# A change to a kernel

A Trainium2 kernel in raw Bass. Each change is traced through the code before it is run; then its result is given, and at the end why.

## The inputs

From the reference program:

~~~python
D_MODEL = 1024
BATCH = 1
SEQ = 512
DEPTH = 2
CHUNK = 64
HEAD_DIM = 64
NORM_EPS = 1e-6
D_RWKV = D_MODEL // 2
N_RWKV_HEADS = D_RWKV // HEAD_DIM
D_CONV = D_MODEL // 2
CONV_WIDTH = 31
LORA_DECAY = 64
LORA_ICLR = 64
LORA_GATE = 128
GN_EPS = 1e-5 * HEAD_DIM
CONV_LN_EPS = 1e-5
COLS_RWKV = 3 * D_RWKV + LORA_DECAY + LORA_ICLR + LORA_GATE
COLS_A = COLS_RWKV + 2 * D_CONV
N_FOX_HEADS = D_MODEL // HEAD_DIM
D_FOX = N_FOX_HEADS * HEAD_DIM
COLS_C = 4 * D_FOX + N_FOX_HEADS
Q_BLOCK = 128
D_FF = 2816
N_A_LAYERS = (DEPTH + 1) // 2
N_C_LAYERS = DEPTH // 2
GRID_W = 64
ROPE_THETA = 10000.0
EPS = 1e-6
MLA_HEADS = 6
MLA_NOPE = 64
MLA_ROPE = 32
MLA_V = 64
MLA_Q_RANK = 256
MLA_KV_RANK = 128
GQA_HEADS = 6
GQA_KV_HEADS = 2
GQA_DIM = 64
GMLP_GROUPS = 4
GMLP_DIM = 64
GMLP_CHUNK = 128
W_A = MLA_HEADS * MLA_V
W_B = GQA_HEADS * GQA_DIM
W_C = GMLP_GROUPS * GMLP_DIM
D_MIX = W_A + W_B + W_C
D_IN = 1568
MEM_TOKENS = 256
MEM_HEADS = 4
MEM_DIM = 128
CONV_W = 3
def setup_inputs(seed=0):
    out = dict(first_inputs(seed))
    for name, value in second_inputs(seed + 1).items():
        if name != "x":
            out[name + "_2"] = value
    return out
def setup_inputs(seed=0):
    import zlib
    import numpy as np
    out = dict(_drawn_inputs(seed))
    spreads = {}
    factors = {'a_lnx_g': 5.072,
     'c_q_norm_g': 7.198,
     'c_k_norm_g': 7.938,
     'mla_q_norm_2': 8.0,
     'gqa_q_norm_2': 8.0,
     'gqa_k_norm_2': 8.0,
     'gmlp_v_norm_2': 5.163,
     'gmlp_b_s_2': 5.412,
     'mem_x_norm_2': 8.0,
     'mem_kv_norm_2': 8.0,
     'ffn_conv_b_2': 8.0}
    for name, (base, spread) in spreads.items():
        noise = np.random.default_rng([zlib.crc32(name.encode()), seed]).standard_normal(out[name].shape)
        drawn = base * np.exp(spread * noise) if base else spread * noise
        out[name] = __import__('jax').numpy.asarray(drawn.astype(out[name].dtype))
    for name, factor in factors.items():
        out[name] = (out[name] * factor).astype(out[name].dtype)
    return out
~~~

## The kernel

This version passes the check below. Parts that the changes do not touch are left out, as marked.

~~~python
from contextlib import ExitStack
import numpy as np
import concourse.bass as bass
from concourse import mybir
ALU = mybir.AluOpType
ACT = mybir.ActivationFunctionType
AX = mybir.AxisListType
F32 = mybir.dt.float32
F32R = mybir.dt.float32r
P128 = 128
T = 512
TT = T // P128
# ... lines 13 to 15 left out
FT = FF // P128
# ... lines 17 to 55 left out
def build(nc, dram, out, phases, final=True):
    ctx = ExitStack()
    with ctx:
# ... lines 59 to 65 left out
        X = sb("X", [128, DT, T])
        HS = sb("HS", [128, 2 * DT, T])
        H, SC = HS[:, 0:DT, :], HS[:, DT:2 * DT, :]
        place["H"], place["SC"] = place["HS"], place["HS"] + 4 * DT * T
        HID = sb("HID", [128, FT, T])
# ... lines 71 to 73 left out
        WK = sb("WK", [128, 38, T])
        RS = sb("RS", [128, 2, T])
        VEC = sb("VEC", [128, NVEC])
        VH = sb("VH", [128, 96])
        OMU = sb("OMU", [128, 18])
        CON = sb("CON", [128, NCON])
        ST = sb("ST", [128, 3, 64])
        AS = sb("AS", [128, 4, 8])
        NRM = sb("NRM", [128, 2, TT])
        PST = sb("PST", [128, 2, TT])
        PS = ctx.enter_context(nc.psum_tensor("PS", [128, 8, 512], F32))
# ... lines 85 to 88 left out
        def S(name):
            if name not in sems:
                sems[name] = ctx.enter_context(nc.semaphore(name))
            return sems[name]
        def vec(name, i, n=1):
            o = VEC_OFF[name]
            return VEC[:, o + i:o + i + n] if isinstance(i, int) else VEC[:, bass.ds(i + o, n)]
        def con(name):
            return CON[:, CON_OFF[name]:CON_OFF[name] + dict(CON_SPEC)[name]]
        ident, ones, blk = con("ident"), con("ones"), con("blk")
# ... lines 99 to 103 left out
        for kind, idx in phases:
# ... lines 105 to 129 left out
        def panels(eng, where, body, start=0, count=None):
# ... lines 131 to 159 left out
        def split_lo(dve, slot, half, m):
            dve.wait_ge(S("w_hi"), m + 1)
            nc.vector.tensor_tensor(WLO[:, slot, :], RAW[:, slot, :], WHI[:, slot, :].bitcast(F32), ALU.subtract).then_inc(S("w_lo"), 1)
        def ahead(split, eng, p, s_):
            if isinstance(p.N, int) and p.N + s_ + 2 >= NT:
                return
            split(eng, p.nslot(s_), p.nhalf(s_) + 1, p.N + (s_ + 2))
# ... lines 167 to 171 left out
        def feature_hi(pe, p, s_, hi, ks, first, i=0, n=T, fresh=None):
# ... lines 173 to 187 left out
        def feature_piece(pe, p, s_, hi, lo, ks, first, last, i=0, n=T, fresh=None):
# ... lines 189 to 260 left out
        def token_piece(pe, p, s_, hi, lo, ks, cols, first, last, tiles=TT):
# ... lines 262 to 326 left out
        def early(pos):
            return pos > 0 and plan[pos - 1][0] in ("mixb", "mem", "ffnc")
        def late(pos):
# ... lines 330 to 386 left out
        def out_product(pe, kind, p, hi, lo, fresh, between=None):
# ... lines 388 to 446 left out
        def joint_act(act, pos):
            act.wait_ge(S("joint_done"), joints[pos] + 1)
            nc.scalar.activation(joint_kept, PS[:, joint_bank(pos), :], ACT.Copy).then_inc(S("joint_copied"), 1)
        def mem_pool(pool):
            pool.wait_ge(S("piece_done"), 2 * FT)
            pool.dma_start(mem_raw, dram["m_mem"]).then_inc(S("mem_loaded"), 16)
# ... lines 453 to 461 left out
        def mem_act(act, where, d):
            if d == 1:
                act.wait_ge(S("mem_loaded"), 16)
                nc.scalar.activation(mem_squares, mem_raw, ACT.Square).then_inc(S("mem_squares"), 1)
            if d == 4:
                act.wait_ge(S("mem_sum"), 1)
                nc.scalar.activation(mem_root, PS[:, mem_sum_bank(where), 0:MEM], ACT.Sqrt, bias=eps[:, 0:1], scale=1.0 / D).then_inc(S("mem_root"), 1)
        def mem_dve(dve, d):
            if d == 2:
                dve.wait_ge(S("mem_squares"), 1)
                for i, w in enumerate((4, 2, 1)):
                    if i:
                        dve.wait_ge(S("mem_tree"), i)
                    nc.vector.tensor_tensor(mem_squares[:, 0:w, :], mem_squares[:, 0:w, :], mem_squares[:, w:2 * w, :], ALU.add).then_inc(S("mem_tree"), 1)
            if d == 5:
                dve.wait_ge(S("mem_root"), 1)
                nc.vector.reciprocal(mem_recip, mem_root).then_inc(S("mem_recip"), 1)
# ... lines 479 to 507 left out
        def post_act(act, kind, where, m, pos, gain):
            n = len(out_pieces(kind))
            for d in range(DT):
# ... lines 511 to 517 left out
                if d < DT - 1:
                    nc.scalar.activation(F[:, d, :], bank(p.slot), ACT.Copy, scale=gain(d)).then_inc(S("panel_out"), 1)
# ... lines 520 to 523 left out
            nc.scalar.activation(PST[:, 0, :], PS[:, 4 * p.slot + 1, 0:T:128], ACT.Sqrt, bias=eps[:, 0:1], scale=1.0 / D).then_inc(S("post_root"), 1)
            nc.scalar.activation(F[:, DT - 1, :], bank(p.slot), ACT.Copy, scale=gain(DT - 1)).then_inc(S("panel_out"), 1)
        def post_dve(dve, kind, where, m):
# ... lines 527 to 537 left out
            nc.vector.reciprocal(PST[:, 1, :], PST[:, 0, :]).then_inc(S("post_recip"), 1)
            ahead(split_lo, dve, p, last)
            dve.wait_ge(S("post_spread"), m + 1)
            def add(k):
                dve.wait_ge(S("post_scaled"), DT * m + k + 1)
                nc.vector.tensor_tensor(X[:, k, :], X[:, k, :], F[:, k, :], ALU.add).then_inc(S("x_post"), 1)
# ... lines 544 to 569 left out
        def res_dve(dve, kind, where, after):
            for d in range(DT):
# ... lines 572 to 575 left out
                nc.vector.tensor_tensor(X[:, d, :], X[:, d, :], bank(p.slot), ALU.add).then_inc(S("panel_out"), 1)
# ... lines 577 to 579 left out
        def parts_act(act, made, at, n, hi0):
            for k in range(n):
                made(act, k)
                nc.scalar.activation(WK_R[:, hi0 + k, :], H[:, k, :], ACT.Copy).then_inc(S("mix_hi"), 1)
        def parts_dve(dve, at, n, hi0):
            for k in range(n):
                dve.wait_ge(S("mix_hi"), at + k + 1)
# ... lines 587 to 604 left out
        def ffn_act(act, n, b):
            apart = late(b["norm"])
            def one(p):
# ... lines 608 to 622 left out
                nc.scalar.activation(at_tile(WK_R, 8, p.e), at_tile(HID, 0, p.e), ACT.Copy).then_inc(S("hidden_hi"), 1)
# ... lines 624 to 644 left out
                nc.vector.tensor_tensor(up, bank(p.slot, 1), RS[:, 1, :], ALU.mult).then_inc(S("panel_out"), 1)
# ... lines 646 to 662 left out
        env = dict(nc=nc, S=S, X=X, H=H, HS=HS, SC=SC, HID=HID, WK=WK, WK_R=WK_R, SC_R=SC_R, H_LO=H_LO, HID_LO=HID_LO, XHI=XHI, RS=RS, VEC=VEC, VH=VH, OMU=OMU,
                   CON=CON, ST=ST, AS=AS, PS=PS, vec=vec, con=con, ident=ident, ones=ones, blk=blk, flat=flat,
                   panels=panels, load_pieces=load_pieces, pe_bank=pe_bank, bank=bank, eps=eps, dram=dram, group=group,
# ... lines 666 to 679 left out
        def _(sp):
            sp.dma_start(VEC[:], dram["vec"]).then_inc(S("vec_loaded"), 16)
            for i in range(DT // 2):
                sp.dma_start(X[:, 2 * i:2 * i + 2, :], dram["x"][:, 2 * i:2 * i + 2, :]).then_inc(S(f"x_loaded{i}"), 16)
# ... lines 684 to 696 left out
            else:
# ... lines 698 to 700 left out
                sp.dma_start(out, X[:]).then_inc(S("stored"), 16)
# ... lines 702 to 735 left out
        def _(dve):
            dve.wait_ge(S("vec_loaded"), 16)
            nc.vector.tensor_scalar(VH[:], vec("ng", 0, 96), 0.5, None, ALU.mult).then_inc(S("half_gains"), 1)
            nc.vector.tensor_scalar(OMU[:, 0:14], vec("mu", 0, 14), -1.0, 1.0, ALU.mult, ALU.add).then_inc(S("one_minus"), 1)
            nc.vector.tensor_scalar(OMU[:, 14:18], vec("k_a", 0, 4), -1.0, 1.0, ALU.mult, ALU.add).then_inc(S("one_minus"), 1)
# ... lines 741 to 799 left out
        self.P0, self.N0, self.e, self.P, self.N, self.half = P0, N0, e, P, N, half
# ... lines 801 to 807 left out
class Steps:
    def __init__(self, eng, sem, at=0):
        self.eng, self.sem, self.n = eng, sem, at
# ... lines 811 to 816 left out
        self.eng.wait_ge(self.sem, self.n)
def memory_attention(env, spec):
    S, PS, AS, nc, ident = env["S"], env["PS"], env["AS"], env["nc"], env["ident"]
    heads, n = spec["heads"], spec["keys"]
    N = heads * TT
# ... lines 822 to 840 stand in the diff
            pe.wait_ge(S("at_copied"), U + 1)
            if t == 0 and h >= 2:
                pe.wait_ge(S("mix_lo"), at + h - 1)
            for b in range(n // 128):
# ... lines 845 to 894 stand in the diff
    N = pairs * TT
    def unit(u):
        return u // TT, u % TT, keys(u % TT)
    def stat(i, U, n=2, j=0):
        o = 2 * (U % 4) + j
        return AS[:, i, o:o + n]
    SCORES, TURNED = spec.get("banks", ((2, 0), 4))
# ... lines 902 to 904 left out
    def scores(pe, U0, u):
        g, t, n = unit(u)
        U = U0 + u
        if u >= 2:
            pe.wait_ge(S("at_exp"), U - 1)
        products = spec["products"](g, t, n)
        for k, pair in enumerate(products):
            for i, (q, k_) in enumerate(pair):
                mm = pe.matmul(PS[:, score_banks(u).start + i, 0:n], q, k_, start=(k == 0), stop=(k == len(products) - 1))
        mm.then_inc(S("at_scores"), 1)
    def top(dve, U0, u):
        g, t, n = unit(u)
        U, banks = U0 + u, score_banks(u)
        dve.wait_ge(S("at_scores"), U + 1)
        if spec.get("causal") is not None:
            o = PS[:, banks, n - 128:n]
            nc.vector.tensor_tensor(o, o, spec["causal"].unsqueeze(1).to_broadcast([128, 2, 128]), ALU.add).then_inc(S("at_masked"), 1)
            dve.wait_ge(S("at_masked"), u + 1)
        nc.vector.reduce_max(stat(1, U), PS[:, banks, 0:n], AX.X, negate=True).then_inc(S("at_max"), 1)
    def exponential(act, U0, u):
        g, t, n = unit(u)
        U = U0 + u
        act.wait_ge(S("at_max"), U + 1)
        if u >= 4:
            act.wait_ge(S("at_turned"), U - 3)
        for i in range(2):
            e = nc.scalar.activation(spec["P"](u % 4, i)[:, 0:n], PS[:, score_banks(u).start + i, 0:n], ACT.Exp, bias=stat(1, U, 1, i),
                                     accum_out=stat(2, U, 1, i))
        e.then_inc(S("at_exp"), 1)
    def normalised(dve, U0, w):
        g, t, n = unit(w)
        dve.wait_ge(S("at_exp"), U0 + w + 1)
        nc.vector.reciprocal(stat(3, U0 + w), stat(2, U0 + w)).then_inc(S("at_recip"), 1)
        dve.wait_ge(S("at_recip"), U0 + w + 1)
        for i in range(2):
            p = spec["P"](w % 4, i)[:, 0:n]
            o = nc.vector.tensor_scalar(p, p, stat(3, U0 + w, 1, i), None, ALU.mult)
        o.then_inc(S("at_norm"), 1)
    def pe(pe, U0, norm0, out0, free=None, beside=None, released=None, begun=0):
        def turn(u):
            g, t, n = unit(u)
            U = U0 + u
            if u == 0 and free:
                pe.wait_ge(S("panel_out"), free)
            pe.wait_ge(S("at_norm"), norm0 + u + 1)
            if u >= 1:
                pe.wait_ge(S("at_copied"), U)
            for i in range(2):
                for b in range(n // 128):
                    mm = pe.transpose(PS[:, TURNED + i, 128 * b:128 * b + 128], spec["P"](u % 4, i)[:, 128 * b:128 * b + 128], ident)
            mm.then_inc(S("at_turned"), 1)
        def pv(u):
            g, t, n = unit(u)
            U = U0 + u
            pe.wait_ge(S("at_copied"), U + 1)
            if t == 0 and g >= 2:
                pe.wait_ge(S("at_out"), out0 + TT * (g - 1))
            if t == 0 and released:
                released(g)
            for b in range(n // 128):
                for i in range(2):
                    mm = pe.matmul(PS[64 * i:64 * i + 64, 6 + g % 2, 128 * t:128 * t + 128], spec["v"](g, i, b),
                                   spec["PT"](u % 2, i)[:, 128 * b:128 * b + 128],
                                   start=(t == 0 and b == 0), stop=(t == TT - 1 and b == n // 128 - 1))
            mm.then_inc(S("at_pv"), 1)
        for u in range(begun, N + 4):
            if u < N:
                scores(pe, U0, u)
            if 0 <= u - 3 < N:
                turn(u - 3)
            if 0 <= u - 4 < N:
                pv(u - 4)
            if beside:
                beside(u)
    def act(act, U0, out, beside=None, begun=0):
        for u in range(begun, N + 6):
            if 0 <= u - 3 < N:
                w = u - 3
                g, t, n = unit(w)
                act.wait_ge(S("at_turned"), U0 + w + 1)
                if w >= 2:
                    act.wait_ge(S("at_pv"), U0 + w - 1)
                nc.scalar.activation(spec["PT2"](w % 2)[:, :, 0:n], PS[:, TURNED:TURNED + 2, 0:n], ACT.Copy).then_inc(S("at_copied"), 1)
            if u < N:
                exponential(act, U0, u)
            if u >= 5 and (u - 5) % TT == TT - 1:
# ... lines 991 to 1001 stand in the diff
                dve.wait_ge(S("at_pv"), U0 + TT * (g + 1))
                if ready:
                    ready(g)
                spec["out"](g, PS[:, 6 + g % 2, :]).then_inc(S("at_out"), TT)
            if u >= 6 and (u - 6) % TT == TT - 1:
                if late:
                    late((u - 6) // TT)
            if beside:
                beside(u)
    return dict(pe=pe, act=act, dve=dve, n=N, scores=scores, top=top, exponential=exponential, normalised=normalised)
def turning(env, name, nf, src, rows=None, banks=(7, 3)):
    S, PS, ident = env["S"], env["PS"], env["ident"]
    rows = rows or (lambda f: 128)
    T_ = 4
    def pe(pe, at):
        for f in range(nf):
            if f >= 2:
                pe.wait_ge(S(name + "_placed"), at + f - 1)
            for t in range(T_):
                mm = pe.transpose(PS[0:rows(f), banks[f % 2], 128 * t:128 * t + 128], src(f, t), ident)
            mm.then_inc(S(name + "_turned"), 1)
    def reader(eng, at, put):
        for f in range(nf):
            eng.wait_ge(S(name + "_turned"), at + f + 1)
            put(f, PS[0:rows(f), banks[f % 2], :]).then_inc(S(name + "_placed"), 1)
    return pe, reader
def make_ffnc(env):
    S, PS, HID, SC, H, vec, nc = (env[k] for k in ("S", "PS", "HID", "SC", "H", "vec", "nc"))
    bank, panels = env["bank"], env["panels"]
# ... lines 1031 to 1035 left out
    def pe(pe, idx, n, b):
        g = env["group"](b, "ffnc", 0)
        panels(pe, g, lambda p: env["first_tiles"](pe, p, b["norm"], 2), 0, 1)
        panels(pe, g, lambda p: env["two_tiles"](pe, p), 1)
# ... lines 1040 to 1043 left out
    def act(act, idx, n, b):
        WK_R = env["WK_R"]
        def one(p, first=False, last=False):
            e = p.e
            for part in range(2):
                if part == 1 or first:
                    env["ahead"](env["split_hi"], act, p, part)
                if part == 0 and first:
                    env["norm_copy"](act, b["norm"], b["P"])
                if part == 0:
                    act.wait_ge(S("cgate_scaled"), e + (FT * n + 1))
                else:
                    act.wait_ge(S("panel_out"), p.P + 1)
                nc.scalar.activation(SC[:, 4 * p.slot + part, :], SC[:, 4 * p.slot + 2 + part, :], ACT.Identity,
                                     bias=vec("fcb", idx * 2 * FT + part * FT + e),
                                     scale=vec("fcw", (idx * 3 + 1) * 2 * FT + part * FT + e)).then_inc(S("centre_tap"), 1)
            act.wait_ge(S("conv_step"), e * 4 + (STEPS * n + 2))
            nc.scalar.activation(SC[:, 4 * p.slot, :], SC[:, 4 * p.slot, :], ACT.Silu).then_inc(S("csilu_done"), 1)
            if not last:
                env["ahead"](env["split_hi"], act, p, 2)
            act.wait_ge(S("hidden_made"), e + (FT * b["hidden"] + 1))
            nc.scalar.activation(at_tile(WK_R, 8, e), at_tile(HID, 0, e), ACT.Copy).then_inc(S("hidden_hi"), 1)
        ends_apart(act, env["group"](b, "ffnc", 0), one)
    def dve(dve, idx, n, b):
        WK_R, HID_LO = env["WK_R"], env["HID_LO"]
        def one(p, first=False, last=False):
            e = p.e
            for part in range(2):
                if part == 1 or first:
                    env["ahead"](env["split_lo"], dve, p, part)
                if part == 0 and first:
                    dve.wait_ge(S("norm_rs"), b["norm"] + 1)
                y, z = SC[:, 4 * p.slot + part, :], SC[:, 4 * p.slot + 2 + part, :]
                dve.wait_ge(S("piece_done"), p.N + (part + 1))
                scaled = nc.vector.tensor_tensor(z, bank(p.slot, part), env["RS"][:, 1, :], ALU.mult)
                if part == 0:
                    scaled.then_inc(S("cgate_scaled"), 1)
                    dve.wait_ge(S("cgate_scaled"), e + (FT * n + 1))
                else:
                    scaled.then_inc(S("panel_out"), 1)
                    dve.wait_ge(S("panel_out"), p.P + 1)
                dve.wait_ge(S("centre_tap"), e * 2 + (2 * FT * n + part + 1))
                for i, tap in enumerate((0, 2)):
                    o, s = (y[:, 1:T], z[:, 0:T - 1]) if tap == 0 else (y[:, 0:T - 1], z[:, 1:T])
                    nc.vector.scalar_tensor_tensor(out=o, in0=s, scalar=vec("fcw", (idx * 3 + tap) * 2 * FT + part * FT + e),
                                                   in1=o, op0=ALU.mult, op1=ALU.add).then_inc(S("conv_step"), 1)
                    dve.wait_ge(S("conv_step"), e * 4 + (STEPS * n + 2 * part + i + 1))
            dve.wait_ge(S("csilu_done"), e + (FT * n + 1))
            nc.vector.tensor_tensor(at_tile(HID, 0, e), SC[:, 4 * p.slot, :], SC[:, 4 * p.slot + 1, :], ALU.mult).then_inc(S("hidden_made"), 1)
            if not last:
                env["ahead"](env["split_lo"], dve, p, 2)
            dve.wait_ge(S("hidden_hi"), e + (FT * b["hidden"] + 1))
            nc.vector.tensor_tensor(at_tile(HID_LO, 0, e), at_tile(HID, 0, e), at_tile(WK_R, 8, e).bitcast(F32),
                                    ALU.subtract).then_inc(S("hidden_lo"), 1)
        ends_apart(dve, env["group"](b, "ffnc", 0), one)
    return dict(sp=sp, pe=pe, act=act, dve=dve)
def make_mem(env):
    S, PS, WK, nc, flat = (env[k] for k in ("S", "PS", "WK", "nc", "flat"))
# ... lines 1102 to 1109 left out
    att = memory_attention(env, dict(
        heads=NHM, keys=MEM,
        q=lambda h, t: qT[:, h, 128 * t:128 * t + 128], k=lambda h: kT[:, h, :], v=lambda h, b: V[:, b, 128 * h:128 * h + 128],
        P=lambda i: WK[:, 20 + i, :], PT=lambda i: WK[:, 24 + i, :], hi=lambda h: WK_R[:, HI0 + h, :], lo=lambda h: H_LO[:, h, :]))
# ... lines 1114 to 1118 left out
    def pool(pool, idx, n, b):
        pool.wait_ge(S("kv_stored0"), 16 * 3)
        pool.wait_ge(S("kv_stored1"), 16 * 2)
        pool.wait_ge(S("joint_stored"), 16 * 3)
        pool.wait_ge(S("norm_squares"), DT * (b["norm"] + 1))
        pool.dma_start(flat(WK, 16, 4 * T), env["kv_dram"][idx]).then_inc(S("mem_loaded"), 16)
    def pe(pe, idx, n, b):
# ... lines 1126 to 1152 stand in the diff
    return dict(sp=sp, pool=pool, pe=pe, act=act, dve=dve, hi0=HI0)
def make_mixc(env):
    S, PS, SC, HID, WK, H, ST, vec, nc, flat = (env[k] for k in ("S", "PS", "SC", "HID", "WK", "H", "ST", "vec", "nc", "flat"))
    bank, eps, con = env["bank"], env["eps"], env["con"]
    NF = 16
    tok = lambda r, a: flat(r, a, TT * D).rearrange("p (t c) -> p t c", t=TT)
# ... lines 1159 to 1178 left out
    def out_hi(g):
        return nc.scalar.activation(WK_R[:, HI0 + g, :], H[:, g, :], ACT.Copy)
    def out_lo(eng, g):
        return eng.tensor_tensor(H_LO[:, g, :], H[:, g, :], WK_R[:, HI0 + g, :].bitcast(F32), ALU.subtract)
    att = pair_attention(env, dict(
        pairs=NF // 2, keys=lambda t: 128 * (t + 1), products=products, causal=con("causal"),
        v=lambda g, i, b: v_tok[:, b, HD * (2 * g + i):HD * (2 * g + i) + HD],
        P=lambda j, i: HID[:, 2 * j + i, :], PT=lambda j, i: WK[:, 32 + 2 * j + i, :], PT2=lambda j: WK[:, 32 + 2 * j:34 + 2 * j, :],
# ... lines 1187 to 1197 left out
        P = b["P"]
# ... lines 1199 to 1245 left out
    def act(act, idx, n, b):
        P = b["P"]
        ahead, hi = env["ahead"], env["split_hi"]
        for i, dst in enumerate((q_tok, k_tok, v_tok)):
# ... lines 1250 to 1261 left out
            if i == 2:
                act.wait_ge(S("fox_sums"), 2)
                nc.scalar.activation(flat_st(1), flat_st(0), ACT.Sqrt, bias=eps[:, 0:1], scale=1.0 / HD).then_inc(S("fox_root"), 1)
# ... lines 1265 to 1277 left out
        st.done(nc.scalar.activation(tmp, tmp, ACT.Exp, scale=-1.0))
        st.sig(nc.scalar.activation(tmp, tmp, ACT.Ln, bias=eps[:, 1:2]))
        def placed(fs):
            for f in fs:
                act.wait_ge(S("fox_turned"), f + 1)
                o, scale = (k_hi(f), vec("ckg", 0)) if f < DT else (q_hi[:, f - DT, :], qg)
                nc.scalar.activation(o, PS[:, TURN_BANKS[f % 4], :], ACT.Copy, scale=scale).then_inc(S("fox_hi"), 1)
        for i in range(4):
# ... lines 1286 to 1288 left out
            if i == 3:
                for u in range(2):
                    att["exponential"](act, b["unit"], u)
                continue
            ahead(hi, act, p, 1)
            act.wait_ge(S("panel_out"), P + 14 + i)
            for f in (2 * i, 2 * i + 1):
                st.sig(nc.scalar.activation(gate[:, f, :], gate[:, f, :], ACT.Sigmoid))
            placed(TURNS[2 * i + 1])
            if i == 0:
                act.wait_ge(S("fox_cum"), 1)
# ... lines 1300 to 1311 stand in the diff
        att["act"](act, b["unit"], out_rounded, last_gates, begun=2)
    def flat_st(i):
        return SCST[:, i, :]
    SCST = env["sb"]("FOXST", [128, 2, 2 * TT * NF])
    def dve(dve, idx, n, b):
        st = Steps(dve, S("fox_dve"))
        st.done(nc.vector.tensor_scalar(qg, vec("cqg", 0), HD ** -0.5, None, ALU.mult))
        g = env["group"](b, "mixc", 0)
        tt, stt = nc.vector.tensor_tensor, nc.vector.scalar_tensor_tensor
        def split(p):
            for s_ in range(2):
                env["ahead"](env["split_lo"], dve, p, s_)
        def sums(i):
            dve.wait_ge(S("fox_squares"), i + 1)
            nc.vector.reduce_sum(SCST[:, 0, 64 * i:64 * i + 64].rearrange("p (t h) -> p t h", t=TT),
                                 tok(SC, 0).rearrange("p t (h c) -> p t h c", c=HD), AX.X).then_inc(S("fox_sums"), 1)
        def scaled(i, x):
            v = x.rearrange("p t (h c) -> p (t h) c", c=HD)
            r = SCST[:, 0, 64 * i:64 * i + 64].unsqueeze(2).to_broadcast([128, 64, HD])
            tt(v, v, r, ALU.mult).then_inc(S("fox_scaled"), 1)
# ... lines 1332 to 1346 left out
        nc.vector.tensor_scalar(logf, logf, vec("fb", 0), None, ALU.add).then_inc(S("panel_out"), 1)
# ... lines 1348 to 1353 left out
        for i in range(4):
            p = gate_panel(b, i)
            env["ahead"](env["split_lo"], dve, p, 0)
            if i == 0:
# ... lines 1358 to 1360 left out
                nc.vector.tensor_tensor_scan(cum, env["cones"], logf, 0.0, ALU.mult, ALU.add).then_inc(S("fox_cum"), 1)
# ... lines 1362 to 1365 left out
            if i == 3:
                for u in range(2):
                    att["top"](dve, b["unit"], u)
                    att["normalised"](dve, b["unit"], u)
            else:
                env["ahead"](env["split_lo"], dve, p, 1)
            dve.wait_ge(S("piece_done"), p.N + 2)
            for half in range(2):
                o = tt(gate[:, 2 * i + half, :], bank(p.slot, half), env["RS"][:, 1, :], ALU.mult)
            o.then_inc(S("panel_out"), 1)
            low(TURNS[2 * i + 1])
            if i == 0:
                dve.wait_ge(S("fox_act"), 7)
                for half in (slice(32, 64), slice(96, 128)):
                    st.sig(stt(out=cum_parts[half], in0=cum[0:32], scalar=-1.0, in1=cum_parts[0:32].bitcast(F32), op0=ALU.mult, op1=ALU.subtract))
        def out_rest(g):
            dve.wait_ge(S("mix_hi"), b["mix"] + g + 1)
            out_lo(nc.vector, g).then_inc(S("mix_lo"), 1)
        def gated(g):
            dve.wait_ge(S("fox_act"), 11 if g < 6 else 13)
# ... lines 1386 to 1392 stand in the diff
    WK_R, HID_LO, H_LO = env["WK_R"], env["HID_LO"], env["H_LO"]
    eps, con, ones, ident = env["eps"], env["con"], env["ones"], env["ident"]
    tt, ts, stt = nc.vector.tensor_tensor, nc.vector.tensor_scalar, nc.vector.scalar_tensor_tensor
    HI0 = 10
    ZK = [[0, 1, 2], [3, 4, 5], [6, 7]]
    NQ, DQ = 6, 96
# ... lines 1399 to 1405 left out
    U = WK[:, 10:12, :]
    uq = flat(WK, 12, 2 * 576).rearrange("p (k c) -> p k c", k=2)
    ukv, ws = flat(WK, 15, 768), flat(WK, 17, 512).rearrange("p (g c) -> p g c", g=4)
    bs = WK[:, 18, 0:256].rearrange("p (g c) -> p g c", g=2)
# ... lines 1410 to 1416 left out
    mixed = [HID[:, 21, :], RS[:, 0, :]]
# ... lines 1418 to 1444 left out
    att = pair_attention(env, dict(
        pairs=NG, keys=lambda t: T, products=products, v=values,
        P=lambda j, i: SC[:, 2 * j + i, :], PT=lambda j, i: HID[:, 11 + 2 * j + i, :], PT2=lambda j: HID[:, 11 + 2 * j:13 + 2 * j, :],
# ... lines 1448 to 1474 left out
    def pool(pool, idx, n, b):
# ... lines 1476 to 1480 left out
        for g in range(4):
            pool.dma_start(bs[64 * (g % 2):64 * (g % 2) + 64, g // 2, :],
                           dram["b_bs"][idx, g:g + 1, :].to_broadcast([64, 128])).then_inc(S("hyb_loaded"), 16)
        pool.dma_start(gains[:, 0:64], dram["b_qg"][idx:idx + 1, :].to_broadcast([128, 64])).then_inc(S("hyb_loaded"), 16)
        pool.dma_start(gains[:, 64:128], dram["b_kg"][idx:idx + 1, :].to_broadcast([128, 64])).then_inc(S("hyb_loaded"), 16)
        for j, (a, z) in enumerate(((0, 1), (0, 2), (3, 4))):
# ... lines 1487 to 1489 left out
            nc.gpsimd.tensor_tensor(SQO[:, a, :], SQO[:, a, :], SQO[:, z, :], ALU.add).then_inc(S("hyb_o_added"), 1)
# ... lines 1491 to 1497 left out
    def pe(pe, idx, n, b):
        P = b["P"]
        A, B = halves(b)
# ... lines 1501 to 1523 left out
        def spatial(gp):
            for t in range(TT):
                for g in (2 * gp, 2 * gp + 1):
                    mm = pe.matmul(PS[64 * (g % 2):64 * (g % 2) + 64, A + gp, 128 * t:128 * t + 128], vv[:, t, 64 * g:64 * g + 64],
                                   ws[:, g, :], start=True, stop=True)
            mm.then_inc(S("spatial"), 1)
        def heads(fs):
            for f in fs:
                if f >= 4:
                    pe.wait_ge(S("heads_lo"), 16 * n + f - 3)
                for t in range(TT):
                    mm = pe.transpose(PS[0:head_rows(f), head_bank(b, f), 128 * t:128 * t + 128], head_src(f, t), ident)
# ... lines 1536 to 1539 left out
        latent(0, A + 2)
        latent(1, A + 3)
# ... lines 1542 to 1547 left out
        up_q(1, A + 2)
        pe.wait_ge(S("lat_placed"), 3 * n + 3)
        up_q(2, B + 2)
        env["feature_piece"](pe, u, 1, env["h_hi"], env["h_lo"], range(DT), True, True, 1)
        pe.wait_ge(S("mla_copied"), 8 * n + 1)
        up_q(3, B)
# ... lines 1554 to 1568 stand in the diff
        pe.wait_ge(S("hyb_dve"), STEPS * n + Q_ROPED)
        heads((10, 11))
        pe.wait_ge(S("gmlp_squares"), 2 * (n + 1))
        token_sums(pe, A + 2, GSQ[:, 0, :], True, False)
        token_sums(pe, A + 2, GSQ[:, 1, :], False, True).then_inc(S("gmlp_sum"), 1)
        heads(range(12, 16))
        pe.wait_ge(S("heads_lo"), 16 * (n + 1))
        pe.wait_ge(S("gmlp_root"), n + 1)
        def beside(u):
# ... lines 1578 to 1580 left out
            if u == att["n"] + 1:
# ... lines 1582 to 1594 left out
    def out_pe(pe, where, n, b, hi, lo):
        first = [env["out_panel"](where, d) for d in range(2)]
        def high(j, d):
            p, k = first[d], ORDER[j]
            slot, w, o = p.nslot(0), slice(128 * k, 128 * k + 128), env["bank"](p.slot)
            pe.wait_ge(S("mix_hi"), b["mix"] + j + 1)
            pe.matmul(o, env["WHI"][:, slot, w], hi(k), start=(j == 0), stop=False)
            pe.matmul(o, env["WLO"][:, slot, w], hi(k), start=False, stop=False)
        def low(j, d):
            p, k = first[d], ORDER[j]
            pe.wait_ge(S("mix_lo"), b["mix"] + j + 1)
# ... lines 1606 to 1626 left out
    def act(act, idx, n, b):
        P = b["P"]
        A, B = halves(b)
        ahead, hi = env["ahead"], env["split_hi"]
# ... lines 1631 to 1637 left out
        def root(a, z, m):
            nc.scalar.activation(MST[:, 1, a:z], MST[:, 0, a:z], ACT.Sqrt, bias=eps[:, 0:1], scale=1.0 / m).then_inc(S("hyb_roots"), 1)
        def latent(f):
            act.wait_ge(S("lat_turned"), 3 * n + f + 1)
            o = (A + 2, A + 3, B + 3)[f]
            copy(cqT[:, f, :] if f < 2 else ckvT, PS[:, o, :],
                 vec("mqn", 2 * idx + f) if f < 2 else vec("mkvn", idx)).then_inc(S("lat_placed"), 1)
# ... lines 1645 to 1678 left out
        for t, o in enumerate((B, A + 2, B + 2)):
            copied_q(t, o)
        st = Steps(act, S("hyb_act"), 2 * n)
        st.done(nc.scalar.activation(vv, vv, ACT.Gelu_apprx_tanh))
        nc.scalar.activation(SQV, vv, ACT.Square).then_inc(S("hyb_squares"), 1)
        act.wait_ge(S("panel_out"), P + 5)
        st.done(nc.scalar.activation(U, U, ACT.Gelu_apprx_tanh))
        act.wait_ge(S("hyb_sums"), 4 * n + 4)
        root(8, 12, 256)
        copied_q(3, B)
# ... lines 1689 to 1695 stand in the diff
            if f == 14:
                act.wait_ge(S("gmlp_sum"), n + 1)
                nc.scalar.activation(MST[:, 1, 0:4], PS[:, A + 2, 0:T:128], ACT.Sqrt, bias=eps[:, 0:1],
                                     scale=1.0 / 256).then_inc(S("gmlp_root"), 1)
            act.wait_ge(S("heads_turned"), 16 * n + f + 1)
            copy(head_hi(f), PS[0:head_rows(f), head_bank(b, f), :], head_scale(f)).then_inc(S("heads_hi"), 1)
        def squared(g):
            act.wait_ge(*((S("at_out"), b["out"] + TT * (g + 1)) if g < NG - 1 else (S("at_pv"), b["unit"] + TT * NG)))
            nc.scalar.activation(SQO[:, g, :], PS[:, 6 + g % 2, :], ACT.Square).then_inc(S("hyb_o_squares"), 1)
        def beside(u):
            if u == 3:
                act.wait_ge(S("gmlp_normed"), 2 * (n + 1))
                for k in (6, 7):
                    copy(WK_R[:, HI0 + k, :], H[:, k, :]).then_inc(S("mix_hi"), 1)
            if u in (13, 15):
                ahead(hi, act, panel(b, 1, 0), (u - 13) // 2)
        att["act"](act, b["unit"], squared, beside)
        act.wait_ge(S("hyb_o_sums"), n + 1)
        nc.scalar.activation(MST[:, 1, 44:52].rearrange("p (i t) -> p i t", i=2), PS[:, 2:4, 0:T:128], ACT.Sqrt, bias=eps[:, 0:1],
                             scale=1.0 / 384).then_inc(S("hyb_o_root"), 1)
        for j in range(6):
            act.wait_ge(S("hyb_o_placed"), 6 * n + j + 1)
            copy(WK_R[:, HI0 + ORDER[2 + j], :], H[:, ORDER[2 + j], :]).then_inc(S("mix_hi"), 1)
    def dve(dve, idx, n, b):
        A, B = halves(b)
        st = Steps(dve, S("hyb_dve"), STEPS * n)
        at0 = st.n
        ahead, rest = env["ahead"], env["split_lo"]
        r = MST[:, 0, :]
        def total(d, s):
            nc.vector.reduce_sum(d, s, AX.X).then_inc(S("hyb_sums"), 1)
# ... lines 1727 to 1741 left out
        pair = lambda x: x.rearrange("p t h (n two) -> p t h n two", two=2)
# ... lines 1743 to 1777 left out
        q2, k2, kin = pair(qr), pair(kr), pair(krope.unsqueeze(2))
# ... lines 1779 to 1783 left out
        for i in range(2):
            dve.wait_ge(S("piece_done"), u[1] + i + 1)
            o = tt(U[:, i, :], PS[:, 4 * (u[0] % 2) + i, :], RS[:, 1, :], ALU.mult)
        o.then_inc(S("panel_out"), 1)
        dve.wait_ge(S("hyb_squares"), 3 * n + 3)
        total(MST[:, 0, 8:12], SQV)
        dve.wait_ge(S("hyb_roots"), 4 * n + 4)
        recip(8, 12)
        scaled(vv, 8, 256).then_inc(S("vv_scaled"), 1)
        dve.wait_ge(S("mla_copied"), 8 * n + 4)
# ... lines 1794 to 1810 stand in the diff
                op1=ALU.subtract).then_inc(S("heads_lo"), 1)
        dve.wait_ge(S("gmlp_root"), n + 1)
        nc.vector.reciprocal(MST[:, 0, 0:4], MST[:, 1, 0:4]).then_inc(S("gmlp_recip"), 1)
        def beside(u):
            if u == 1:
                dve.wait_ge(S("gmlp_spread"), n + 1)
                dve.wait_ge(S("gmlp_y"), 2 * (n + 1))
                for gp in range(2):
                    stt(out=H[:, 6 + gp, :], in0=U[:, gp, :], scalar=vec("on", DT * idx + 6 + gp), in1=PS[:, 7, :],
# ... lines 1820 to 1822 left out
            if u == 4:
                for j, k in enumerate((6, 7)):
                    dve.wait_ge(S("mix_hi"), b["mix"] + j + 1)
                    tt(H_LO[:, k, :], H[:, k, :], WK_R[:, HI0 + k, :].bitcast(F32), ALU.subtract).then_inc(S("mix_lo"), 1)
        def ready(g):
# ... lines 1828 to 1831 left out
        nc.vector.reciprocal(MST[:, 0, 44:52], MST[:, 1, 44:52]).then_inc(S("hyb_o_recip"), 1)
        dve.wait_ge(S("at_out"), b["out"] + att["n"])
        for j in range(7):
# ... lines 1835 to 1839 left out
            if j >= 1:
                k = ORDER[1 + j]
                dve.wait_ge(S("mix_hi"), b["mix"] + j + 2)
                tt(H_LO[:, k, :], H[:, k, :], WK_R[:, HI0 + k, :].bitcast(F32), ALU.subtract).then_inc(S("mix_lo"), 1)
    return dict(sp=sp, pool=pool, pe=pe, act=act, dve=dve, hi0=HI0, out_pe=out_pe)
def make_mixa(env):
    S, PS, SC, HID, WK, H, RS, ST, vec, nc, flat = (env[k] for k in ("S", "PS", "SC", "HID", "WK", "H", "RS", "ST", "vec", "nc", "flat"))
    eps, con, ones, blk, ident, bank, OMU = (env[k] for k in ("eps", "con", "ones", "blk", "ident", "bank", "OMU"))
# ... lines 1848 to 1898 left out
    for at, count in FILL.items():
# ... lines 1900 to 1933 left out
    def pool(pool, idx, n, b):
# ... lines 1935 to 1943 left out
        pool.dma_start(flat(HID, 8, DT * MEM), env["memn_dram"][0]).then_inc(S("mem_loaded"), 16)
        for g in range(5):
            if g == 2:
                pool.wait_ge(S("inverse"), 1)
                pool.wait_ge(S("wy_done"), 4)
                pool.dma_start(flat(HID, 16, DT * MEM), env["memn_dram"][1]).then_inc(S("mem_loaded"), 16)
# ... lines 1950 to 1956 left out
    def pe(pe, idx, n, b):
        P = b["P"]
# ... lines 1959 to 1981 left out
        def kv_unit(u):
# ... lines 1983 to 1986 left out
            if u % 64 == 0:
                pe.wait_ge(S("mem_loaded"), 32 + 16 * l)
# ... lines 1989 to 2183 left out
        P = b["P"]
# ... lines 2185 to 2302 left out
    def dve(dve, idx, n, b):
        P = b["P"]
        ve = nc.vector
        tt, stt = ve.tensor_tensor, ve.scalar_tensor_tensor
# ... lines 2307 to 2472 left out
    return dict(sp=sp, pool=pool, pe=pe, act=act, dve=dve, hi0=HI0)
def makers():
    return dict(ffnc=make_ffnc, mem=make_mem, mixc=make_mixc, mixb=make_mixb, mixa=make_mixa)
# ... lines 2476 to 2563 left out
def kernel(**inputs):
# ... lines 2565 to 2568 left out
    dram = {n[3:]: nc.dram_tensor(n, a.shape, mybir.dt.from_np(a.dtype), kind="ExternalInput").ap()
# ... lines 2570 to 2577 left out
~~~

## The check

Each version is built for the chip and then run in the instruction-level simulator with its race detector on. The run must end, and the outputs must be finite and agree with the reference within bounds. A version can fail by a data race, a semaphore race, a deadlock, NaN or inf, wrong values, a read of memory that it has not written, or a refusal by the build. The simulator fills memory that was never written with NaN and refuses most reads of bytes that still belong to an earlier tile. The race detector takes semaphore waits and drains, with what follows from them, as order. Queue order serves between TensorE's matmuls and transposes, except in the row-tile case below; on another engine it does not order a compute instruction's write after an earlier compute instruction's read, whatever the distance. It also counts as data races, when nothing orders them, two engines on one PSUM bank and 32-partition quadrant, reads included; two matmuls from different row tiles of one tiling mode into one bank and quadrant; and two Pool instructions in which different Q7 cores both read or both write the same 16 partitions, the cores being counted from each operand's start partition. A wait on an engine's compute instruction covers its earlier compute instructions. Most reads of SBUF or PSUM bytes last written under another tensor's name are refused, padding included.

## Change 1, to the kernel above

~~~diff
--- before.py
+++ after.py
@@ -822,19 +822,40 @@
     P, PT = spec["P"], spec["PT"]
     def stat(i, U):
         return AS[:, i, U % 8:U % 8 + 1]
-    def pe(pe, U0, norm0, at):
-        def scores(u):
-            U = U0 + u
-            if u >= 3:
-                pe.wait_ge(S("at_exp"), U - 2)
-            pe.matmul(PS[:, u % 3, 0:n], spec["q"](u // TT, u % TT), spec["k"](u // TT), start=True, stop=True).then_inc(S("at_scores"), 1)
+    EARLY = 3
+    def scores(pe, U0, u):
+        U = U0 + u
+        if u >= 3:
+            pe.wait_ge(S("at_exp"), U - 2)
+        pe.matmul(PS[:, 1 + u % 3, 0:n], spec["q"](u // TT, u % TT), spec["k"](u // TT), start=True, stop=True).then_inc(S("at_scores"), 1)
+    def exponential(act, U0, u):
+        U = U0 + u
+        act.wait_ge(S("at_max"), U + 1)
+        if u >= 4:
+            act.wait_ge(S("at_turned"), U - 3)
+        nc.scalar.activation(P(u % 4)[:, 0:n], PS[:, 1 + u % 3, 0:n], ACT.Exp, bias=stat(1, U),
+                             accum_out=stat(2, U)).then_inc(S("at_exp"), 1)
+    def top(dve, U0, u):
+        U = U0 + u
+        dve.wait_ge(S("at_scores"), U + 1)
+        nc.vector.reduce_max(stat(1, U), PS[:, 1 + u % 3, 0:n], AX.X, negate=True).then_inc(S("at_max"), 1)
+    def normalised(dve, U0, w):
+        dve.wait_ge(S("at_exp"), U0 + w + 1)
+        nc.vector.reciprocal(stat(3, U0 + w), stat(2, U0 + w)).then_inc(S("at_recip"), 1)
+        dve.wait_ge(S("at_recip"), U0 + w + 1)
+        p = P(w % 4)[:, 0:n]
+        nc.vector.tensor_scalar(p, p, stat(3, U0 + w), None, ALU.mult).then_inc(S("at_norm"), 1)
+    def pe(pe, U0, norm0, at, projected):
+        turn_banks = (7, 4 * (projected % 2))
         def turn(u):
             U = U0 + u
             pe.wait_ge(S("at_norm"), norm0 + u + 1)
+            if u == 1:
+                pe.wait_ge(S("panel_out"), projected - 1)
             if u >= 2:
                 pe.wait_ge(S("at_copied"), U - 1)
             for b in range(n // 128):
-                mm = pe.transpose(PS[:, 3 + u % 2, 128 * b:128 * b + 128], P(u % 4)[:, 128 * b:128 * b + 128], ident)
+                mm = pe.transpose(PS[:, turn_banks[u % 2], 128 * b:128 * b + 128], P(u % 4)[:, 128 * b:128 * b + 128], ident)
             mm.then_inc(S("at_turned"), 1)
         def pv(u):
             h, t, U = u // TT, u % TT, U0 + u
@@ -845,50 +866,41 @@
                 mm = pe.matmul(PS[:, 5 + h % 2, 128 * t:128 * t + 128], spec["v"](h, b), PT(u % 3)[:, 128 * b:128 * b + 128],
                                start=(t == 0 and b == 0), stop=(t == TT - 1 and b == n // 128 - 1))
             mm.then_inc(S("at_pv"), 1)
-        for u in range(N + 4):
+        for u in range(EARLY, N + 4):
+            if u == N - TT:
+                pe.wait_ge(S("panel_out"), projected)
             if u < N:
-                scores(u)
+                scores(pe, U0, u)
             if 0 <= u - 3 < N:
                 turn(u - 3)
             if 0 <= u - 4 < N:
                 pv(u - 4)
-    def act(act, U0):
-        for u in range(N + 6):
+    def act(act, U0, projected):
+        turn_banks = (7, 4 * (projected % 2))
+        for u in range(EARLY, N + 6):
             if 0 <= u - 3 < N:
                 w = u - 3
                 act.wait_ge(S("at_turned"), U0 + w + 1)
                 if w >= 3:
                     act.wait_ge(S("at_pv"), U0 + w - 2)
-                nc.scalar.activation(PT(w % 3)[:, 0:n], PS[:, 3 + w % 2, 0:n], ACT.Copy).then_inc(S("at_copied"), 1)
+                nc.scalar.activation(PT(w % 3)[:, 0:n], PS[:, turn_banks[w % 2], 0:n], ACT.Copy).then_inc(S("at_copied"), 1)
             if u < N:
-                U = U0 + u
-                act.wait_ge(S("at_max"), U + 1)
-                if u >= 4:
-                    act.wait_ge(S("at_turned"), U - 3)
-                nc.scalar.activation(P(u % 4)[:, 0:n], PS[:, u % 3, 0:n], ACT.Exp, bias=stat(1, U),
-                                     accum_out=stat(2, U)).then_inc(S("at_exp"), 1)
+                exponential(act, U0, u)
             if u >= 5 and (u - 5) % TT == TT - 1:
                 h = (u - 5) // TT
                 act.wait_ge(S("at_pv"), U0 + TT * (h + 1))
                 nc.scalar.activation(spec["hi"](h), PS[:, 5 + h % 2, :], ACT.Copy).then_inc(S("mix_hi"), 1)
     def dve(dve, U0, at):
-        for u in range(N + 6):
+        for u in range(EARLY, N + 6):
             if u < N:
-                U = U0 + u
-                dve.wait_ge(S("at_scores"), U + 1)
-                nc.vector.reduce_max(stat(1, U), PS[:, u % 3, 0:n], AX.X, negate=True).then_inc(S("at_max"), 1)
-            if 0 <= u - 1 < N:
-                w = u - 1
-                dve.wait_ge(S("at_exp"), U0 + w + 1)
-                nc.vector.reciprocal(stat(3, U0 + w), stat(2, U0 + w)).then_inc(S("at_recip"), 1)
-                dve.wait_ge(S("at_recip"), U0 + w + 1)
-                p = P(w % 4)[:, 0:n]
-                nc.vector.tensor_scalar(p, p, stat(3, U0 + w), None, ALU.mult).then_inc(S("at_norm"), 1)
+                top(dve, U0, u)
+            if EARLY <= u - 1 < N:
+                normalised(dve, U0, u - 1)
             if u >= 5 and (u - 5) % TT == TT - 1:
                 h = (u - 5) // TT
                 dve.wait_ge(S("mix_hi"), at + h + 1)
                 nc.vector.tensor_tensor(spec["lo"](h), PS[:, 5 + h % 2, :], spec["hi"](h).bitcast(F32), ALU.subtract).then_inc(S("mix_lo"), 1)
-    return dict(pe=pe, act=act, dve=dve, n=N)
+    return dict(pe=pe, act=act, dve=dve, n=N, early=range(EARLY), scores=scores, exponential=exponential, top=top, normalised=normalised)
 def pair_attention(env, spec):
     S, PS, AS, nc, ident = env["S"], env["PS"], env["AS"], env["nc"], env["ident"]
     pairs, keys = spec["pairs"], spec["keys"]
@@ -991,11 +1003,11 @@
                 out((u - 5) // TT)
             if beside:
                 beside(u)
-    def dve(dve, U0, late=None, beside=None, ready=None, begun=0):
+    def dve(dve, U0, late=None, beside=None, ready=None, begun=0, finished=0):
         for u in range(begun, N + 7):
             if u < N:
                 top(dve, U0, u)
-            if 0 <= u - 1 < N and (u > begun or not begun):
+            if finished <= u - 1 < N:
                 normalised(dve, U0, u - 1)
             if u >= 5 and (u - 5) % TT == TT - 1:
                 g = (u - 5) // TT
@@ -1126,27 +1138,40 @@
         qk = env["group"](b, "mem", 0)
         def q_one(p):
             env["pe_bank"](pe, p)
+            if p.e == 3:
+                pe.wait_ge(S("mem_loaded"), 64 + 16 * n)
+                for u in att["early"]:
+                    att["scores"](pe, b["unit"], u)
             env["feature_piece"](pe, p, 0, env["h_hi"], env["h_lo"], range(DT), True, True)
         env["panels"](pe, qk, lambda p: env["first_tiles"](pe, p, b["norm"], 1), 0, 1)
         env["panels"](pe, qk, q_one, 1, 3)
-        pe.wait_ge(S("panel_out"), b["P"] + 4)
-        pe.wait_ge(S("mem_loaded"), 64 + 16 * n)
-        att["pe"](pe, b["unit"], b["pair"], b["mix"])
+        att["pe"](pe, b["unit"], b["pair"], b["mix"], b["P"] + 4)
     def act(act, idx, n, b):
         ahead, hi, qk = env["ahead"], env["split_hi"], env["group"](b, "mem", 0)
         env["panels"](act, qk, lambda p: ahead(hi, act, p, 0), 0, 1)
         env["norm_copy"](act, b["norm"], b["P"])
-        env["panels"](act, qk, lambda p: ahead(hi, act, p, 0), 1, 3)
-        att["act"](act, b["unit"])
+        env["panels"](act, qk, lambda p: ahead(hi, act, p, 0), 1, 2)
+        for u in att["early"]:
+            att["exponential"](act, b["unit"], u)
+        env["panels"](act, qk, lambda p: ahead(hi, act, p, 0), 3, 1)
+        att["act"](act, b["unit"], b["P"] + 4)
     def dve(dve, idx, n, b):
         qk = env["group"](b, "mem", 0)
         def q_one(p):
-            env["ahead"](env["split_lo"], dve, p, 0)
+            if p.e < 3:
+                env["ahead"](env["split_lo"], dve, p, 0)
+            else:
+                for u in att["early"]:
+                    att["top"](dve, b["unit"], u)
+                for u in att["early"]:
+                    att["normalised"](dve, b["unit"], u)
             if p.is_first():
                 dve.wait_ge(S("norm_rs"), b["norm"] + 1)
             dve.wait_ge(S("piece_done"), p.N + 1)
             nc.vector.scalar_tensor_tensor(out=at_tile(WK, 12, p.e), in0=bank(p.slot), scalar=128 ** -0.5, in1=env["RS"][:, 1, :],
                                            op0=ALU.mult, op1=ALU.mult).then_inc(S("panel_out"), 1)
+            if p.e == 3:
+                env["ahead"](env["split_lo"], dve, p, 0)
         env["panels"](dve, qk, q_one, 0, 1)
         env["panels"](dve, qk, q_one, 1, 3)
         att["dve"](dve, b["unit"], b["mix"])
@@ -1300,12 +1325,13 @@
                 for half in (slice(0, 32), slice(64, 96)):
                     st.sig(nc.scalar.activation(cum_parts[half], cum[0:32], ACT.Copy, scale=-1.0))
         def out_rounded(g):
-            act.wait_ge(S("at_out"), b["out"] + TT * (g + 1))
-            out_hi(g).then_inc(S("mix_hi"), 1)
+            for k in {6: (), 7: (6, 7)}.get(g, (g,)):
+                act.wait_ge(S("at_out"), b["out"] + TT * (k + 1))
+                out_hi(k).then_inc(S("mix_hi"), 1)
         def last_gates(u):
             if u == att["n"] - 4:
                 ahead(hi, act, gate_panel(b, 3), 1)
-            if u == att["n"] - 1:
+            if u == att["n"] + 2:
                 act.wait_ge(S("panel_out"), P + 17)
                 for f in (6, 7):
                     st.sig(nc.scalar.activation(gate[:, f, :], gate[:, f, :], ACT.Sigmoid))
@@ -1386,7 +1412,7 @@
         def second_weights(u):
             if u == att["n"] - 4:
                 env["ahead"](env["split_lo"], dve, gate_panel(b, 3), 1)
-        att["dve"](dve, b["unit"], out_rest, second_weights, gated, begun=2)
+        att["dve"](dve, b["unit"], out_rest, second_weights, gated, begun=2, finished=2)
     return dict(sp=sp, pe=pe, act=act, dve=dve, hi0=HI0)
 def make_mixb(env):
     S, PS, SC, HID, WK, H, RS, vec, nc, flat = (env[k] for k in ("S", "PS", "SC", "HID", "WK", "H", "RS", "vec", "nc", "flat"))
@@ -1554,15 +1580,16 @@
         for t, o in enumerate((A + 2, B + 2, B, A + 2)):
             pe.wait_ge(S("mla_copied"), 8 * n + 2 + t)
             up_kv(t, o)
+            if t == 2:
+                pe.wait_ge(S("vv_scaled"), n + 1)
+                pe.wait_ge(S("panel_out"), P + 5)
+                spatial(0)
+                spatial(1)
         pe.wait_ge(S("hyb_dve"), STEPS * n + G_ROPED)
         pe.wait_ge(S("mla_copied"), 8 * n + 6)
         heads((0, 1))
         pe.wait_ge(S("mla_copied"), 8 * n + 7)
         heads((2, 3))
-        pe.wait_ge(S("vv_scaled"), n + 1)
-        pe.wait_ge(S("panel_out"), P + 5)
-        spatial(0)
-        spatial(1)
         pe.wait_ge(S("mla_copied"), 8 * n + 8)
         pe.wait_ge(S("hyb_dve"), STEPS * n + K_ROPED)
         heads(range(4, 10))
@@ -1689,7 +1716,7 @@
         for t, o in enumerate((A + 2, B + 2, B, A + 2)):
             copied_kv(t, o)
         for f in range(16):
-            if f == 10:
+            if f == 8:
                 act.wait_ge(S("gmlp_y"), 2 * (n + 1))
                 for k in range(2):
                     nc.scalar.activation(GSQ[:, k, :], U[:, k, :], ACT.Square).then_inc(S("gmlp_squares"), 1)
@@ -1794,17 +1821,16 @@
         rope(q2[:, :, :, :, 0], q2[:, :, :, :, 1], table("cosa", 16), table("sina", 16), q2[:, :, :, :, 0], q2[:, :, :, :, 1],
              [128, TT, NQ, 16])
         assert st.n - at0 == Q_ROPED
+        for gp in range(2):
+            dve.wait_ge(S("spatial"), 2 * n + gp + 1)
+            stt(out=mixed[gp].rearrange("p (t c) -> p t c", t=TT), in0=PS[:, A + gp, :].rearrange("p (t c) -> p t c", t=TT),
+                scalar=vec("vn", 2 * idx + gp), in1=bs[:, gp, :].unsqueeze(1).to_broadcast([128, TT, 128]),
+                op0=ALU.mult, op1=ALU.add).then_inc(S("mixed_scaled"), 1)
+        dve.wait_ge(S("mixed_scaled"), 2 * (n + 1))
+        dve.wait_ge(S("hyb_act"), 2 * (n + 1))
+        for gp in range(2):
+            tt(U[:, gp, :], U[:, gp, :], mixed[gp], ALU.mult).then_inc(S("gmlp_y"), 1)
         for f in range(16):
-            if f == 6:
-                for gp in range(2):
-                    dve.wait_ge(S("spatial"), 2 * n + gp + 1)
-                    stt(out=mixed[gp].rearrange("p (t c) -> p t c", t=TT), in0=PS[:, A + gp, :].rearrange("p (t c) -> p t c", t=TT),
-                        scalar=vec("vn", 2 * idx + gp), in1=bs[:, gp, :].unsqueeze(1).to_broadcast([128, TT, 128]),
-                        op0=ALU.mult, op1=ALU.add).then_inc(S("mixed_scaled"), 1)
-                dve.wait_ge(S("mixed_scaled"), 2 * (n + 1))
-                dve.wait_ge(S("hyb_act"), 2 * (n + 1))
-                for gp in range(2):
-                    tt(U[:, gp, :], U[:, gp, :], mixed[gp], ALU.mult).then_inc(S("gmlp_y"), 1)
             dve.wait_ge(S("heads_hi"), 16 * n + f + 1)
             z = PS[0:head_rows(f), head_bank(b, f), :]
             stt(out=head_lo(f), in0=z, scalar=head_scale(f), in1=head_hi(f).bitcast(F32), op0=ALU.mult,
~~~

### Trace

1. Hunks in order.
 - Memory attention: scores move from banks 0..2 to 1..3. The transposes move from banks 3/4 to 7 and `4 * (projected % 2)`. Units 0..2 are done early, so the loops start at 3.
 - Pair attention: the test on `normalised` becomes `finished <= u - 1 < N`.
 - make_mem: the early units go around q panel 3, and DVE's `ahead` for that panel moves after its evacuation.
 - make_mixc: `mix_hi` of g=6 moves to the g=7 call, the last sigmoids move from u=31 to u=34, and `finished=2` is passed.
 - make_mixb: `spatial` moves between `up_kv` t=2 and t=3, the GSQ squares from f=10 to f=8, and the `mixed`/`gmlp_y` work from f=6 to before the f loop.

2. Memory attention, q operands. N = 4*4 = 16. Units 0..2 are head 0, t=0..2, and they read `qT` head 0, written by panel 0 (`at_tile(WK, 12, p.e)`, `panel_out` P+1). Is that awaited? PE runs `pe_bank(pe, p)` for e=3 first. Its body is left out, but two slots alternate, so reusing panel 1's bank needs `panel_out` >= P+2, which covers heads 0 and 1. Units 4..7 (head 1) follow. Head 2 begins at u=8, after `turn(1)` at u=4 waited for `projected - 1` = P+3. Head 3 begins at u=12 = N-TT, where `pe.wait_ge(S("panel_out"), projected)` stands before `scores(12)`. Every head is covered.

3. PSUM in that block. Panel e uses bank 4*((P+e)%2). With projected = P+4, the second turn bank is that of panels 0 and 2, not that of panel 3. Panel 2's reader finishes at P+3, which `turn(1)` awaits. Early scores in 1..3 and pv in 5/6 miss banks 0 and 4. Bank 7 is first written by `turn(0)`, after `at_norm`, which DVE raises after its `norm_rs` wait and three evacuations, so norm sums and spreads there have been consumed. The same goes for 1..3: PE's bank wait for panel 3 follows DVE's first evacuation, itself after `norm_rs`. Score reuse: `scores(3)` into bank 1 waits `at_exp` U0+1, and `scores(15)` waits U0+13. The exponential itself follows the max, so both readers are done.

4. SBUF in that block. P(0..2) is WK 20..22, now written while panel 3 still reads h_hi/h_lo. Could these overlap? ffnc writes `at_tile(WK_R, 8, e)`, tiles 8..29, while its later panels read the same normed operands, so the operands are outside that range. K and V in WK 16..19 are awaited by `mem_loaded` 64 + 16n before the early scores. AS columns use U % 8, unchanged.

5. Waiting cycles around panel 3.
 - PE: bank wait, scores 0..2, then the panel 3 product.
 - ACT: `ahead` for e=1,2, exponentials 0..2, `ahead` for e=3.
 - DVE: `ahead` up to e=2, top 0..2, normalised 0..2, evacuation, `ahead` e=3.
 - `ahead` splits piece N+2, so panel 3's weights were made at e=1, before any early unit. DVE's tops need only PE's scores; the exponentials need `at_max`; the evacuation needs panel 3's product, which depends on nothing later. DVE's last split needs `w_hi` from ACT's e=3 split, which can follow panel 3's completion.
 - No cycle is visible, provided that `panels` unrolls a count of 3 so that `p.e == 3` is a Python integer test. The helper is left out.

6. The steady loop. u=3: PE scores(3), turn(0) with `at_norm` norm0+1 already raised; ACT copies 0, then exponential(3); DVE top(3), and normalised is skipped because u-1=2 < EARLY. u=4: DVE normalises 3 after `at_exp` U0+4; ACT's exponential(4) waits `at_turned` U0+1. u=10: ACT copies w=7, awaiting `at_pv` U0+5, from pv(4) at PE's u=8. End: turn(15) at u=18, pv(15) at u=19 after `at_copied` U0+16, so the turn banks are empty when the output product starts. Each unit is counted once: 3 early plus 13.

7. Pair attention's test. For mixc, begun=2: formerly u > 2, hence w from 2; now finished=2 gives w from 2. For mixb, begun=0 and finished=0 give w from 0. The two forms agree.

8. mixc tail, N=32. Can DVE's `gated(6)` wait block ACT's sigmoid? DVE at u=32 runs normalised(31) first, then waits `fox_act` 13. ACT at u=32..34 copies w=29..31, needing turns up to 31 and pv up to 29. pv(28) needs `at_out` for g up to 5, raised at DVE u=28. So ACT reaches u=34 and its sigmoids; `panel_out` P+17 was raised in the gate loop. DVE then puts out g=6, and at u=33 `out_rest(6)` awaits `mix_hi` mix+7. ACT raises it at u=36 for k=6 before it waits for k=7, whose `at_out` comes from DVE u=36. The order drains. Counts of `mix_hi` remain in order 6, 7.

9. mixb, `spatial` earlier. It writes A and A+1, with `vv_scaled` and `panel_out` P+5 still awaited. At t=2 PE has already awaited `mla_copied` 8n+4, which ACT raises after its roots, and DVE's `vv_scaled` stands before its own `mla_copied` 8n+4 wait, so nothing circles. up_kv uses A+2, B+2, B, so no bank is shared. Head banks were already live beside unread spatial results: heads 4..9 could issue before DVE read them at f=6. The heads' four-deep reuse thus stays clear of A and A+1.

10. `mixed` earlier. Destinations are HID 21 and RS row 0. Formerly `heads_hi` up to 6 stood before them; now heads 0..5 may still be pending. Does a head source, or a rope temporary, lie in HID 21? Most of the layout (lines 1399 to 1405 and 1410 to 1416) is left out. The old f=6 point did not await Q_ROPED through the heads, so Q rope's buffers are evidently apart from HID 21 or waited on by its own steps. RS row 1 is the live norm row; row 0 has no printed late reader. `mixed_scaled` and `hyb_act` waits still precede the in-place U product.

11. GSQ at f=8. `gmlp_y` is now raised before DVE's loop, so ACT cannot starve there; PE awaits `gmlp_squares` only after heads 10 and 11. ACT has awaited heads 0..7, not 8 and 9, so an alias of GSQ with those sources would race; GSQ's place is left out.

12. Weighing. No printed line yields a failure. The riskiest printed new access is `turn(1)` into the q panels' bank, closed by `pe.wait_ge(S("panel_out"), projected - 1)`. What remains is hidden layout for HID 21 and GSQ, where the failure would be a data race. The forecast is a pass.

Verdict before the run: it passes the check (chance of passing: 77 in 100).

### Result

The version passed the check.

## Why change 1 passed

A near version deadlocked:

~~~text
DeadlockException: Deadlock detected!
simulate(): machine quiescent with 41 timeline(s) still parked — deadlock:
  core 0 I-1321: parked on SemWait { wait: SyncWait { sync_type: semaphore, id: 134, ant_name: Some("at_pv"), wait_mode: sem_ge_imm, wait_value: Some(32), wait_reg: None }, receive_overhead_ns: 8 }
  core 0 I-16561: parked on SemWait { wait: SyncWait { sync_type: semaphore, id: 192, ant_name: Some("at_copied"), wait_mode: sem_ge_imm, wait_value: Some(31), wait_reg: None }, receive_overhead_ns: 29 }
[cut]
~~~

From that version to this one:

~~~diff
--- before.py
+++ after.py
@@ -1326,6 +1326,7 @@
                     st.sig(nc.scalar.activation(cum_parts[half], cum[0:32], ACT.Copy, scale=-1.0))
         def out_rounded(g):
-            act.wait_ge(S("at_out"), b["out"] + TT * (g + 1))
-            out_hi(g).then_inc(S("mix_hi"), 1)
+            for k in {6: (), 7: (6, 7)}.get(g, (g,)):
+                act.wait_ge(S("at_out"), b["out"] + TT * (k + 1))
+                out_hi(k).then_inc(S("mix_hi"), 1)
         def last_gates(u):
             if u == att["n"] - 4:
~~~

The weakest place is the mixc tail, where the gate sigmoids moved to `if u == att["n"] + 2:`, that is u=34. DVE's `gated(6)` at u=32 waits `fox_act` 13, which those sigmoids raise. ACT also reaches `out_rounded(6)` at u=32. In the near version it waits there for `at_out` `b["out"] + 28`, which DVE raises only after `gated(6)`, so ACT never reaches u=34.

`for k in {6: (), 7: (6, 7)}.get(g, (g,)):` breaks that cycle. At u=32 `out_rounded(6)` waits for nothing, at u=34 ACT issues the sigmoids, and at u=36 it rounds 6 and then 7. DVE's `out_rest(6)` at u=33 merely waits until then.

The message fits. ACT stopped at u=32 after copying w=29, leaving `at_copied` at 30 if the unit base is 0. I-16561 wants 31, which is likely PE's `turn(31)`, the first instruction at PE's u=34 to need it; `pv(30)` behind it needs 31 too. I-1321 wants `at_pv` 32, which cannot come; the message does not name its engine. The deciding rule comes from the code: each engine issues its waits in program order, and two waits form the ring, DVE's for `fox_act` 13 and ACT's for `at_out` in `out_rounded(6)`; the two waits in the message are not links of it.

On a chip. No chip run of this version is shown, and a pass in the simulator leaves that open.

The trace in hindsight. The forecast was right. Step 8 decided it: it asked whether `gated(6)` can block ACT's sigmoid and followed u=32 to u=36. Its counts hold: `at_pv` 30 before copying w=31, `at_out` 24 before pv(28), `mix_hi` mix+7 at DVE u=33. 

Step 8 did not say that the emptied entry for 6 is what opens the ring, and step 12 ranked `turn(1)` as riskiest, while the near run broke in the mixc tail.

Steps 2, 3, 4 and 5 rested on unprinted `pe_bank`, `panels` and operand layout, and steps 10 and 11 on unprinted places for HID 21's neighbours and GSQ. The pass settles those doubts for the simulator's check only.

To carry over. When work that raises a semaphore is moved later in one engine's loop, list every wait that engine now meets before it, and check that none needs an engine which is itself waiting for that semaphore.
